# A change to a kernel

A Trainium2 kernel in Tile. Each change is traced through the code before it is run; then its result is given, and at the end why.

## The reference

~~~python
import math
import jax, jax.numpy as jnp
from jax import lax
import numpy as np
D_MODEL = 1024
BATCH = 1
SEQ = 512
DEPTH = 2
FOX_HEADS = 8
FOX_HEAD_DIM = 64
DIFF_HEADS = 4
DIFF_HEAD_DIM = 64
DIFF_V_DIM = 2 * DIFF_HEAD_DIM
FOX_WIDTH = FOX_HEADS * FOX_HEAD_DIM
DIFF_WIDTH = DIFF_HEADS * DIFF_V_DIM
MIX_WIDTH = FOX_WIDTH + DIFF_WIDTH
D_FF = 2816
Q_BLOCK = 128
ROPE_THETA = 10000.0
NORM_EPS = 1e-5
FFN_RES_WEIGHT = 0.5
IN_SPLITS = [FOX_WIDTH, FOX_WIDTH, FOX_WIDTH, FOX_HEADS,
             2 * DIFF_HEADS * DIFF_HEAD_DIM, 2 * DIFF_HEADS * DIFF_HEAD_DIM, DIFF_WIDTH]
IN_COLS = int(sum(IN_SPLITS))
IN_OFFSETS = [int(v) for v in np.cumsum(IN_SPLITS)[:-1]]
kernel_name = "hymba_fox_diffattn_macaron"
def _rmsnorm(x, gain):
    x32 = x.astype(jnp.float32)
    y = x32 * lax.rsqrt(jnp.mean(x32 * x32, axis=-1, keepdims=True) + NORM_EPS)
    return (y * gain.astype(jnp.float32)).astype(x.dtype)
def _swiglu(h, w_gate_up, w_down):
    g, u = jnp.split(h @ w_gate_up, 2, axis=-1)
    return (jax.nn.silu(g) * u) @ w_down
def _rope_tables(seq, dim):
    inv_freq = 1.0 / (ROPE_THETA ** (jnp.arange(0, dim, 2, dtype=jnp.float32) / dim))
    pos = jnp.arange(seq, dtype=jnp.float32)
    freqs = pos[:, None] * inv_freq[None, :]
    emb = jnp.concatenate([freqs, freqs], axis=-1)
    return jnp.cos(emb), jnp.sin(emb)
def _apply_rope(t, cos, sin):
    t32 = t.astype(jnp.float32)
    t1, t2 = jnp.split(t32, 2, axis=-1)
    rot = jnp.concatenate([-t2, t1], axis=-1)
    return (t32 * cos + rot * sin).astype(t.dtype)
def _causal_block_attention(q_f, k_f, v_f, cum_f, q_d, k_d, v_d, lam):
    B, Hf, S, Df = q_f.shape
    Hd, Dh = q_d.shape[1], q_d.shape[-1]
    Dv = v_d.shape[-1]
    nb = S // Q_BLOCK
    qf_blk = jnp.moveaxis(q_f.reshape(B, Hf, nb, Q_BLOCK, Df), 2, 0)
    cf_blk = jnp.moveaxis(cum_f.reshape(B, Hf, nb, Q_BLOCK), 2, 0)
    qd_blk = jnp.moveaxis(q_d.reshape(B, Hd, 2, nb, Q_BLOCK, Dh), 3, 0)
    k_pos = jnp.arange(S)
    scale_f = Df ** -0.5
    scale_d = Dh ** -0.5
    def one_block(args):
        qf, cf, qd, blk = args
        q_pos = blk * Q_BLOCK + jnp.arange(Q_BLOCK)
        causal = k_pos[None, :] <= q_pos[:, None]
        s_f = jnp.einsum('bhqd,bhkd->bhqk', qf, k_f).astype(jnp.float32) * scale_f
        s_f = s_f + cf[..., :, None] - cum_f[..., None, :]
        s_f = jnp.where(causal, s_f, -jnp.inf)
        p_f = jax.nn.softmax(s_f, axis=-1)
        o_f = jnp.einsum('bhqk,bhkd->bhqd', p_f.astype(v_f.dtype), v_f)
        s_d = jnp.einsum('bhcqd,bhckd->bhcqk', qd, k_d).astype(jnp.float32) * scale_d
        s_d = jnp.where(causal, s_d, -jnp.inf)
        p_d = jax.nn.softmax(s_d, axis=-1)
        a_d = p_d[:, :, 0] - lam * p_d[:, :, 1]
        o_d = jnp.einsum('bhqk,bhkd->bhqd', a_d.astype(v_d.dtype), v_d)
        return o_f, o_d
    o_f, o_d = lax.map(one_block, (qf_blk, cf_blk, qd_blk, jnp.arange(nb)))
    o_f = jnp.moveaxis(o_f, 0, 2).reshape(B, Hf, S, Df)
    o_d = jnp.moveaxis(o_d, 0, 2).reshape(B, Hd, S, Dv)
    return o_f, o_d
def _hybrid_mixer(h, w_in, forget_bias, lq1, lk1, lq2, lk2, subln, w_out, lambda_init):
    B, S, _ = h.shape
    proj = h @ w_in
    fq, fk, fv, ff, dq, dk, dv = jnp.split(proj, IN_OFFSETS, axis=-1)
    to_heads_f = lambda t: t.reshape(B, S, FOX_HEADS, FOX_HEAD_DIM).transpose(0, 2, 1, 3)
    q_f, k_f, v_f = to_heads_f(fq), to_heads_f(fk), to_heads_f(fv)
    log_f = jax.nn.log_sigmoid((ff + forget_bias).astype(jnp.float32))
    cum_f = jnp.cumsum(log_f.transpose(0, 2, 1), axis=-1)
    to_heads_d = lambda t: t.reshape(B, S, DIFF_HEADS, 2, DIFF_HEAD_DIM).transpose(0, 2, 3, 1, 4)
    cos, sin = _rope_tables(S, DIFF_HEAD_DIM)
    q_d = _apply_rope(to_heads_d(dq), cos, sin)
    k_d = _apply_rope(to_heads_d(dk), cos, sin)
    v_d = dv.reshape(B, S, DIFF_HEADS, DIFF_V_DIM).transpose(0, 2, 1, 3)
    lam = (jnp.exp(jnp.sum(lq1.astype(jnp.float32) * lk1.astype(jnp.float32)))
           - jnp.exp(jnp.sum(lq2.astype(jnp.float32) * lk2.astype(jnp.float32)))
           + lambda_init)
    o_f, o_d = _causal_block_attention(q_f, k_f, v_f, cum_f, q_d, k_d, v_d, lam)
    o_d = _rmsnorm(o_d, subln) * (1.0 - lambda_init)
    o_f = o_f.transpose(0, 2, 1, 3).reshape(B, S, FOX_WIDTH)
    o_d = o_d.transpose(0, 2, 1, 3).reshape(B, S, DIFF_WIDTH)
    return jnp.concatenate([o_f, o_d], axis=-1) @ w_out
def setup_inputs(seed: int = 0) -> dict:
    key = jax.random.key(seed)
    ks = jax.random.split(key, 20)
    nrm = lambda k, shape, fan_in: jax.random.normal(k, shape, jnp.float32) * fan_in ** -0.5
    gain = lambda k, shape: 1.0 + 0.02 * jax.random.normal(k, shape, jnp.float32)
    return {
        "x": jax.random.normal(ks[0], (BATCH, SEQ, D_MODEL), jnp.float32),
        "ffn1_norm": gain(ks[1], (DEPTH, D_MODEL)),
        "ffn1_w_gate_up": nrm(ks[2], (DEPTH, D_MODEL, 2 * D_FF), D_MODEL),
        "ffn1_w_down": nrm(ks[3], (DEPTH, D_FF, D_MODEL), D_FF),
        "mix_norm": gain(ks[4], (DEPTH, D_MODEL)),
        "w_in": nrm(ks[5], (DEPTH, D_MODEL, IN_COLS), D_MODEL),
        "forget_bias": jax.random.uniform(ks[6], (DEPTH, FOX_HEADS), jnp.float32, 1.0, 4.0),
        "lambda_q1": 0.1 * jax.random.normal(ks[7], (DEPTH, DIFF_HEAD_DIM), jnp.float32),
        "lambda_k1": 0.1 * jax.random.normal(ks[8], (DEPTH, DIFF_HEAD_DIM), jnp.float32),
        "lambda_q2": 0.1 * jax.random.normal(ks[9], (DEPTH, DIFF_HEAD_DIM), jnp.float32),
        "lambda_k2": 0.1 * jax.random.normal(ks[10], (DEPTH, DIFF_HEAD_DIM), jnp.float32),
        "diff_subln": gain(ks[11], (DEPTH, DIFF_V_DIM)),
        "w_out": nrm(ks[12], (DEPTH, MIX_WIDTH, D_MODEL), MIX_WIDTH),
        "ffn2_norm": gain(ks[13], (DEPTH, D_MODEL)),
        "ffn2_w_gate_up": nrm(ks[14], (DEPTH, D_MODEL, 2 * D_FF), D_MODEL),
        "ffn2_w_down": nrm(ks[15], (DEPTH, D_FF, D_MODEL), D_FF),
        "final_norm": gain(ks[16], (D_MODEL,)),
    }
def reference(x, ffn1_norm, ffn1_w_gate_up, ffn1_w_down, mix_norm, w_in, forget_bias,
              lambda_q1, lambda_k1, lambda_q2, lambda_k2, diff_subln, w_out,
              ffn2_norm, ffn2_w_gate_up, ffn2_w_down, final_norm):
    for layer in range(DEPTH):
        lambda_init = 0.8 - 0.6 * math.exp(-0.3 * layer)
        x = x + FFN_RES_WEIGHT * _swiglu(_rmsnorm(x, ffn1_norm[layer]),
                                         ffn1_w_gate_up[layer], ffn1_w_down[layer])
        x = x + _hybrid_mixer(_rmsnorm(x, mix_norm[layer]), w_in[layer], forget_bias[layer],
                              lambda_q1[layer], lambda_k1[layer], lambda_q2[layer],
                              lambda_k2[layer], diff_subln[layer], w_out[layer], lambda_init)
        x = x + FFN_RES_WEIGHT * _swiglu(_rmsnorm(x, ffn2_norm[layer]),
                                         ffn2_w_gate_up[layer], ffn2_w_down[layer])
    return _rmsnorm(x, final_norm)
_drawn_inputs = setup_inputs
def setup_inputs(seed=0):
    import zlib
    import numpy as np
    out = dict(_drawn_inputs(seed))
    spreads = {}
    factors = {'ffn1_norm': 4.097,
     'lambda_q2': 4.713,
     'diff_subln': 16.326,
     'ffn2_norm': 5.817,
     'final_norm': 8.139,
     'mix_norm': 2.762}
    for name, (base, spread) in spreads.items():
        noise = np.random.default_rng([zlib.crc32(name.encode()), seed]).standard_normal(out[name].shape)
        drawn = base * np.exp(spread * noise) if base else spread * noise
        out[name] = __import__('jax').numpy.asarray(drawn.astype(out[name].dtype))
    for name, factor in factors.items():
        out[name] = (out[name] * factor).astype(out[name].dtype)
    return out
~~~

## The kernel

This version passes the check below. Parts that the changes do not touch are left out, as marked.

~~~python
import math
from contextlib import ExitStack
import concourse.bass as bass
import concourse.tile as tile
from concourse import mybir
from concourse._compat import with_exitstack
F32 = mybir.dt.float32
F32R = mybir.dt.float32r
BF16 = mybir.dt.bfloat16
AF = mybir.ActivationFunctionType
ALU = mybir.AluOpType
AX = mybir.AxisListType
P = 128
S = 512
D = 1024
KT = D // P
KP = KT // 2
FF = 2816
DEPTH = 2
FOX_H = 8
# ... lines 21 to 27 stand in the diff
TARGET = [128, 238, 290, 344, 393, 490, 497, 522, 525, 552, 560, 590, 604, 616]
CHUNKS = (512, 512, 256, 512, 512, 512)
COL0 = [sum(CHUNKS[:i]) for i in range(len(CHUNKS))]
BLOCKS = ("11", "12", "21", "22")
B11, B21, B22, T1, T2, T3, T4 = range(7)
# ... lines 33 to 39 stand in the diff
def trunk(ctx, tc, xT, x, gains, gain_row, w_gu, w_dn, w_in, w_ff, w_out, fbias, lams, subln, consts, rope, out):
    nc = tc.nc
    act, dve, pool, pe, sp = nc.scalar, nc.vector, nc.gpsimd, nc.tensor, nc.sync
    const = ctx.enter_context(tc.tile_pool(name="const", bufs=1))
    sb = ctx.enter_context(tc.tile_pool(name="sb", bufs=1))
    sm = ctx.enter_context(tc.tile_pool(name="sm", bufs=4))
    ps = ctx.enter_context(tc.tile_pool(name="ps", bufs=1, space=bass.MemoryType.PSUM))
    dram = ctx.enter_context(tc.tile_pool(name="dram", bufs=2, space=bass.MemoryType.DRAM))
    turn = {}
    def nxt(key, n):
        i = turn.get(key, 0)
        turn[key] = i + 1
        return i % n
    def psum(tag, name=None):
        return ps.tile([P, S], F32, tag=tag, name=name or f"ps_{tag}", bufs=3 if tag == "a" else 5)
    def home(tag, shape, dt, name):
# ... lines 56 to 145 stand in the diff
        PARTS += [("u", c), ("d", c - 1)]
    PARTS.append(("d", NCH - 1))
    def part_order(kind, c):
        if kind == "u":
            return FIRST if c == 0 else STEADY
        return FINAL if c == NCH - 1 else STEADY
    xt_ = [None] * KP
    len_x = list(range(KP)) * DEPTH
    OUT_K = (4, 5, 6, 7, 0, 1, 2)
    for n in range(2 * DEPTH):
        l = n // 2
        if n % 2 == 1:
            for i in range(24 + len(OUT_K)):
                k = OUT_K[i - 24] if i >= 24 else None
                tag = MIX[i % 3] if i < 24 else None if k >= 4 else MIX[(i - 28) % 3]
                stream.append(plain(w_in[l, i] if i < 24 else w_out[l, k], f"R{(i + 1) % 3}", tag))
# ... lines 162 to 182 stand in the diff
        tag, w = ready.pop(0)
        now[0] = None if keep else tag
        return w
    gains_sb = const.tile([P, 7, KT], F32, name="gains_sb")
    ngains = const.tile([P, 7, KT], F32, name="ngains")
# ... lines 188 to 191 left out
    act.dma_start(out=gains_sb, in_=gains)
    act.activation(out=zero, in_=zero, func=AF.Silu)
    warm_ps = psum("b")
# ... lines 195 to 200 left out
    ones = const.tile([P, P], F32R, name="ones")
# ... lines 202 to 205 left out
    xs = [const.tile([P, D], F32, name=f"x{t}") for t in range(NB)]
    def first_consts():
        sp.dma_start(out=ident, in_=consts[:, 0:P])
        stage = home("s2", [P, 1024], F32, "stage")
        sp.dma_start(out=stage[:, 0:3 * P], in_=consts[:, P:4 * P])
# ... lines 211 to 214 left out
        pool.memset(eps_t, EPS)
        sp.dma_start(out=subln_sb, in_=subln)
        sp.dma_start(out=fb_sb, in_=fbias.partition_broadcast(P))
        for j in range(2):
            pool.memset(rf(pt3[j][:, 0:P]), 0.0)
    def refine(y, v, t):
        dve.tensor_tensor(out=t, in0=v, in1=y, op=ALU.mult)
        dve.tensor_tensor(out=t, in0=t, in1=y, op=ALU.mult)
        dve.tensor_scalar(out=t, in0=t, scalar1=-0.5, scalar2=1.5, op0=ALU.mult, op1=ALU.add)
# ... lines 224 to 254 stand in the diff
            o = e * S + half * 256
            hi, lo = xt_[kp][:, o:o + 256], xt_[kp][:, 2 * S + o:2 * S + o + 256]
            act.activation(out=hi, in_=src[:, e], func=AF.Copy, scale=g)
            dve.scalar_tensor_tensor(out=lo, in0=src[:, e], scalar=g, in1=rf(hi), op0=ALU.mult, op1=ALU.subtract)
    bt = {}
    def form_tiles(i, name):
        return home(f"XA{i}", [P, 2, 4, 256], F32R, name), home(f"XB{i}", [P, 2, 3, 256], F32R, name)
    def form(xf, f, ts):
        t, i = (xf[0], f) if f < 4 else (xf[1], f - 4)
        return t[:, 0, i, ts], t[:, 1, i, ts]
    def form_split(t, ws, i0, i1):
        split(ws, t[:, 0, i0:i1], t[:, 1, i0:i1])
    def prep_forms(n, half, kp, src=None):
        src = turn_x(half, kp) if src is None else src
        g = [gains_sb[:, n, 2 * kp + e:2 * kp + e + 1] for e in range(2)]
        ng = ngains[:, n, 2 * kp:2 * kp + 1]
        if half == 0:
            b = bt[kp] = t_tile([P, 2, 256], F32, "bt", kp)
            for e in range(2):
                act.activation(out=b[:, e], in_=src[:, e], func=AF.Copy, scale=g[e])
            xt_[kp] = form_tiles(kp, f"xf{kp}")
            form_split(xt_[kp][0], b, 0, 2)
            return
        b = bt.pop(kp)
        w = home(f"w{kp % 2}", [P, 5, 256], F32, "ws")
        act.activation(out=w[:, 0], in_=src[:, 1], func=AF.Copy, scale=g[1])
        dve.scalar_tensor_tensor(out=w[:, 1], in0=src[:, 0], scalar=ng, in1=b[:, 0], op0=ALU.mult, op1=ALU.add)
        dve.scalar_tensor_tensor(out=w[:, 3], in0=src[:, 0], scalar=ng, in1=w[:, 0], op0=ALU.mult, op1=ALU.add)
        rest(w, b[:, 1])
        form_split(xt_[kp][0], w[:, 0:2], 2, 4)
        form_split(xt_[kp][1], w[:, 2:5], 0, 3)
    def rest(w, b21):
        dve.scalar_tensor_tensor(out=w[:, 2], in0=w[:, 1], scalar=-1.0, in1=w[:, 0], op0=ALU.mult, op1=ALU.subtract)
        dve.scalar_tensor_tensor(out=w[:, 4], in0=w[:, 2], scalar=-1.0, in1=b21, op0=ALU.mult, op1=ALU.subtract)
    def mm3(p, lhs, rhs, start, stop, again=False):
        (lh, ll), (rh, rl) = lhs, rhs
# ... lines 291 to 315 stand in the diff
        r = (4 + 4 * c) % 6
        spots = {nm: [(r + 2 * i + p) % 6 for p in range(2)] for i, nm in enumerate(("p1", "p5", "u2"))}
        tl = {nm: [None, None] for nm in spots}
        hs = [[None, None], [None, None]]
        pa = banks("b", "ps_c")
        def keep(nm, p, src):
            t = tl[nm][p] = t_tile([P, S], F32, nm, spots[nm][p])
            act.copy(out=t[:, 0:cols], in_=src[:, 0:cols])
        def done(q, p):
            rc, nr = norm["rc"], norm["nr"]
            t1, t2 = p, 2 + p
            cs = slice(0, cols)
# ... lines 328 to 335 left out
            elif q == "2":
                dve.tensor_tensor(out=w("p1"), in0=own["b"][p][:, cs], in1=w("p1"), op=ALU.add)
                act.activation(out=w("p1"), in_=w("p1"), func=AF.Silu, scale=rc[:, t1:t1 + 1])
            elif q == "7":
                dve.tensor_tensor(out=w("p5"), in0=pa[p][:, cs], in1=w("p5"), op=ALU.add)
            elif q == "3":
                dve.tensor_tensor(out=w("u2"), in0=own["c"][p][:, cs], in1=w("u2"), op=ALU.add)
                norm["mark"] = act.activation(out=w("u2"), in_=w("u2"), func=AF.Silu, scale=rc[:, t2:t2 + 1])
            if q == "4":
                dve.scalar_tensor_tensor(out=w("p1"), in0=pa[p][:, cs], scalar=nr[:, t1:t1 + 1], in1=w("p1"),
                                         op0=ALU.mult, op1=ALU.mult)
                hs[0][p] = w("p1")
            if q == ("3" if order.index("3") > order.index("7") else "7"):
# ... lines 349 to 369 stand in the diff
        for kp in range(CHUNKS[c] // 256):
            def one(kp=kp):
                pj = [psum("ab"[j], "ps_t") for j in range(2)]
                for j in range(2):
                    for e in range(2):
                        for p in range(2):
                            o = (2 * kp + e) * P
                            pe.transpose(pj[j][:, e * 256 + p * P:e * 256 + (p + 1) * P], hs[j][p][:, o:o + P], ident)
                s1, s2 = [p.rearrange("p (e s) -> p e s", e=2) for p in pj]
                b = home(f"b{kp}", [P, 2, 256], F32, "hb")
                act.copy(out=b, in_=s1)
                w = home(f"w{kp}", [P, 5, 256], F32, "ws")
                act.copy(out=w[:, 0], in_=s2[:, 1])
                dve.tensor_tensor(out=w[:, 1], in0=b[:, 0], in1=s2[:, 0], op=ALU.subtract)
                dve.tensor_tensor(out=w[:, 3], in0=w[:, 0], in1=s2[:, 0], op=ALU.subtract)
                rest(w, b[:, 1])
                if where[kp][0] == "X":
                    f = form_tiles(where[kp][1], "hf")
                    parts = [(f[1], w[:, 2:5], 0, 3), (f[0], w[:, 0:2], 2, 4)]
                else:
                    t = home(where[kp], [P, 2, 7, 256], F32R, "hf")
                    f = t, t[:, :, 4:7]
                    parts = [(t, w, 2, 7)]
                yf.append(f)
                form_split(f[0], b, 0, 2)
                for p in parts:
                    form_split(*p)
            out_.append(one)
        return out_
    def down(c, order, after, yf, x_done):
        pa, own = banks("b", "ps_c"), {}
        kps = CHUNKS[c] // 256
        def upd(t, half, src, scale):
            xc = xs[t][:, half * S:(half + 1) * S]
            dve.scalar_tensor_tensor(out=xc, in0=src, scalar=scale, in1=xc, op0=ALU.mult, op1=ALU.add)
        def done(q, p):
# ... lines 406 to 408 left out
            elif q == "5":
                upd(t2, 1, own["c"][p], -0.5)
            elif q == "6":
                upd(t2, 0, pa[p], 0.5)
            elif q == "2":
                upd(t1, 0, own["b"][p], 0.5)
            elif q == "7":
                upd(t2, 1, pa[p], -0.5)
            elif q == "3":
# ... lines 418 to 452 stand in the diff
        tri_f = home("V1", [P, S], F32, "tri_f")
        side.update(rope=rt, lt=lt, tri_f=tri_f)
        with tc.issue_after(norm["mark"].ins):
            act.dma_start(out=rt, in_=rope)
# ... lines 457 to 464 stand in the diff
            xg.append((xk[:, o:o + S], xk[:, 2 * S + o:3 * S + o]))
        rope_t = [side["rope"][:, i] for i in range(2)]
        lt, tri_f = side["lt"], side["tri_f"]
        wf = lt[:, 6].rearrange("p (k h) -> p k h", h=FOX_H)
        tri = home("V2", [P, S], F32R, "tri")
        pg = [home(f"G{3 + i}", [P, 2048], F32, f"pg{i}") for i in range(2)]
# ... lines 471 to 474 left out
        def pm_tile():
            return pg[nxt("pm", 2)][:, 1280:1792]
# ... lines 477 to 517 left out
        def v_mm():
            pv = [psum(c) for c in V_BANKS]
            for b in range(4):
                wh, wl = next_w(2)
                for kk in range(2):
                    k = 2 * b + kk
                    sl = slice(kk * S, (kk + 1) * S)
                    xh, xl = xg[k]
                    for t in range(NB):
                        ts = slice(t * P, (t + 1) * P)
# ... lines 528 to 557 left out
        def gates():
# ... lines 559 to 573 left out
            m, a, e, r, s2, sr, sn = [zt[:, i] for i in range(7)]
# ... lines 575 to 603 left out
        def split_q(t):
            qkt = [home(f"XB{nxt('qk', KP)}", [P, 3, S], F32R, "qk") for _ in range(2)]
            q1 = [t[:, 2] for t in qkt]
            for m in range(2):
                own = slice(64 * m, 64 * m + 64)
# ... lines 609 to 641 left out
        def proj(name, first=False):
            res, wait = [], []
            for c in range(2):
                wh, wl = next_w(2 if name != ("f", 3) else 1 - c)
                p = psum("a")
                for k in range(KT):
                    sl = slice(k * P, (k + 1) * P)
                    mm3(p, (wh[:, sl], wl[:, sl]), xg[k], k == 0, k == KT - 1)
                    if wait and k == 3:
                        finish_norm()
                        evict(*wait.pop())
                    yield 3
                if first and c == 0:
                    nrm["dg"] = diag()
                    wait.append((name, c, p, res))
                else:
                    evict(name, c, p, res)
            qk[name] = res
        units = [("d", h) for h in range(DIFF_H)] + [("f", h) for h in range(FOX_H)]
# ... lines 661 to 672 left out
        def softmax_step(u, qb):
            kind, h = units[u]
            n = (qb + 1) * P
            st = sm.tile([P, 6], F32, tag="st", name="st", bufs=6)
            if kind == "d":
                q1, kk = qk[("d", h)]
                pm = []
                for m in range(2):
# ... lines 681 to 684 left out
                    act.activation(out=e[:, 0:n], in_=e[:, 0:n], func=AF.Exp, scale=-1.0, bias=st[:, m:m + 1],
                                   accum_out=st[:, 2 + m:3 + m])
# ... lines 687 to 693 left out
            else:
# ... lines 695 to 700 left out
                dve.tensor_tensor_reduce(out=e, in0=p[:, 0:n], in1=cbs[h][:, 0:n], op0=ALU.add, op1=ALU.min,
                                         scale=1.0, scalar=3.0e38, accum_out=st[:, 0:1])
# ... lines 703 to 733 left out
        def pv_step(u, kb):
# ... lines 735 to 738 left out
            th, tl, cols = pts.pop((u, kb))
            hs = slice(h * P, (h + 1) * P)
# ... lines 741 to 752 left out
            if kind == "d":
                o = os_[h // 2][:, h % 2]
                act.copy(out=o, in_=po)
                sq = t_tile([P, S], F32, "osq")
# ... lines 757 to 770 left out
            else:
                if h % 2 == 0:
                    fo["u"] = pm_tile()
                own = slice(64 * (h % 2), 64 * (h % 2) + 64)
# ... lines 775 to 781 left out
        def diff_norm():
# ... lines 783 to 793 left out
            def one(h):
# ... lines 795 to 807 left out
        def out_mm(p, g, half, k, first, last):
            (t, c), (wh, wl) = g, wo[k]
            ts = slice((2 * half + t) * P, (2 * half + t + 1) * P)
            oh, ol = ovt[k]
            sl = slice(c * S, (c + 1) * S)
            mm3(p, (oh[:, ts], ol[:, ts]), (wh[:, sl], wl[:, sl]), first, last)
        def out_add(p, g, half):
            t, c = g
            xc = xs[2 * half + t][:, c * S:(c + 1) * S]
            dve.tensor_tensor(out=xc, in0=p, in1=xc, op=ALU.add)
        po1 = {}
        def out_early():
            for i, k in enumerate(early):
                take_wo(k)
                for g in GROUPS[:3]:
                    if i == 0:
                        po1[g] = psum("a")
# ... lines 825 to 827 left out
            po1[g] = psum("b")
            for i, k in enumerate(early):
                out_mm(po1[g], g, 0, k, i == 0, False)
                yield 3
            take_wo(2)
            for g in GROUPS:
# ... lines 834 to 839 stand in the diff
            wo[3] = split(got, w3[:, 0], w3[:, 1])
            ensure(1)
# ... lines 842 to 845 left out
            po2 = {g: psum("a" if i < 3 else "b") for i, g in enumerate(GR2)}
# ... lines 847 to 849 left out
            for kp in range(KP):
# ... lines 851 to 860 left out
        def run(g):
            for _ in g:
                pass
        early = [4, 5, 6, 7, 0, 1]
        def filler():
# ... lines 866 to 873 left out
            for p_, n in ((proj(("d", 3)), 3), (proj(("f", 0)), 3)):
                for _ in range(n):
                    yield next(p_)
                next(gt)
                yield from p_
            yield from fox_v()
# ... lines 880 to 886 stand in the diff
            while done[0] < n:
                w = next(fill, None)
                if w is None:
                    return
                done[0] += w
        fill_to(LEAD)
        target = [LEAD] + TARGET
        for s in range(4 * len(units) + 5 + LAG):
# ... lines 895 to 910 left out
            if 0 <= v < len(units):
                pv_step(v, kb)
            pace(3)
        while later:
            later.pop(0)()
        run(fill)
# ... lines 917 to 1042 stand in the diff
    c[i, i] = 1.0
    c[:, P:2 * P] = np.where(i[None, :] <= i[:, None], 0.0, 1e30)
    c[:, 2 * P:2 * P + S] = (np.arange(S)[None, :] >= i[:, None]).astype(np.float32)
# ... lines 1046 to 1050 left out
def kernel(**inp):
# ... lines 1052 to 1106 left out
    aps = [nc.dram_tensor(n, v.shape, mybir.dt.from_np(v.dtype), kind="ExternalInput").ap()
           for n, v in arrays.items()]
    aps.append(nc.dram_tensor("out", (S, D), F32, kind="ExternalOutput").ap())
# ... lines 1110 to 1114 left out
~~~

## The check

Each version is built for the chip and then run in the instruction-level simulator with its race detector on. The run must end, and the outputs must be finite and agree with the reference within bounds. A version can fail by a data race, a semaphore race, a deadlock, NaN or inf, wrong values, a read of memory that it has not written, or a refusal by the build. The simulator fills memory that was never written with NaN and refuses most reads of bytes that still belong to an earlier tile. Tile gives a tile its slot at its first write; tiles of one tag take their slots in the order in which the code first writes them, while other ready work may be reordered; a deadlock over slots is found when the kernel is built. The race detector takes semaphore waits and drains, with what follows from them, as order. Queue order serves between TensorE's matmuls and transposes, except in the row-tile case below; on another engine it does not order a compute instruction's write after an earlier compute instruction's read, whatever the distance. It also counts as data races, when nothing orders them, two engines on one PSUM bank and 32-partition quadrant, reads included; two matmuls from different row tiles of one tiling mode into one bank and quadrant; and two Pool instructions in which different Q7 cores both read or both write the same 16 partitions, the cores being counted from each operand's start partition. A wait on an engine's compute instruction covers its earlier compute instructions. Most reads of SBUF or PSUM bytes last written under another tensor's name are refused, padding included.

## Change 1, to the kernel above

~~~diff
--- before.py
+++ after.py
@@ -21,7 +21,7 @@
 DIFF_H = 4
 NB = S // P
 EPS = 1e-5
-WARM = 10
+WARM = 18
 V_BANKS = "aaab"
 LAG = 1
 LEAD = 70
@@ -33,7 +33,7 @@
 XFORM = {"1": B11, "2": B21, "3": B22, "4": T4, "5": T1, "6": T2, "7": T3}
 STEADY = "1562734"
 FIRST = "1256374"
-FINAL = "1267453"
+FINAL = "1265734"
 def rf(t):
     return t.bitcast(F32)
 @with_exitstack
@@ -56,90 +56,105 @@
         return sb.tile(shape, dt, tag=tag, name=name, bufs=1)
     def t_tile(shape, dt, name, i=None):
         return home(f"t{nxt('t', 6) if i is None else i}", shape, dt, name)
+    step = [1024]
     def split(src, hi, lo):
         act.copy(out=hi, in_=src)
         dve.tensor_tensor(out=lo, in0=src, in1=rf(hi), op=ALU.subtract)
+        return hi, lo
+    def split_w(src, hi, lo):
+        w = min(step[0], src.shape[-1])
+        for o in range(0, src.shape[-1], w):
+            split(src[:, o:o + w], hi[:, o:o + w], lo[:, o:o + w])
         return hi, lo
     def ring_tile(tag, cols):
         g = home(tag, [P, 2, 1024], F32R, "wg")
         return g[:, 0, :cols], g[:, 1, :cols]
     def raw_tile(tag, cols, src):
         t = home(tag, [P, 1024], F32, "raw")
-        sp.dma_start(out=t[:, :cols], in_=src)
+        w = min(step[0], cols)
+        for o in range(0, cols, w):
+            sp.dma_start(out=t[:, o:o + w], in_=src[:, o:o + w])
         return t[:, :cols]
     RING = ("G4", "G3", "G2", "G0", "G1")
     MIX = ("G1", "G2", "G0")
     stream = []
-    def forms(order, groups, cols, where, down, ring0):
-        raw, sums = {}, {}
-        def blk(b, h):
-            if (b, h) not in raw:
-                tag, src = where(b, h)
-                raw[b, h] = raw_tile(tag, cols, src)
-            return raw[b, h]
-        def add(out_, a, b):
-            dve.tensor_tensor(out=out_, in0=a, in1=b, op=ALU.add)
-            return out_
-        def five(h):
-            if ("5", h) not in sums:
-                s = home("s0" if down else f"s{h}", [P, 1024], F32, "fs")[:, :cols]
-                sums["5", h] = add(s, blk("21", h), blk("22", h))
-            return sums["5", h]
-        def six(h):
-            if ("6", h) not in sums:
-                s5 = five(h)
-                s = home("s1", [P, 1024], F32, "fs")[:, :cols] if down else s5
-                sums["6", h] = add(s, s5, blk("11", h))
-            return sums["6", h]
-        def source(f, h):
-            if f == "5":
-                return five(h)
+    busy = set()
+    def forms(order, groups, cols, where, ring0):
+        raw = {}
+        keys = [(f, h) for f in order for h in range(groups)]
+        if order == FIRST:
+            keys[:2 * groups] = [(f, h) for h in range(groups) for f in order[:2]]
+        seen = set()
+        last = {"11": ("2", "6"), "12": ("3",), "22": ("4",), "5": ("5", "6"), "7": ("7",)}
+        def get(b, h, must=True):
+            if (b, h) in raw:
+                return raw[b, h]
+            tag = where(b, h)[0]
+            if tag in busy:
+                assert not must, (tag, b, h)
+                return None
+            busy.add(tag)
+            if b in "57":
+                one, two = {"5": ("21", "22"), "7": ("11", "21")}[b]
+                t = raw_tile(tag, cols, where(one, h)[1])
+                pool.dma_start(out=t, in_=where(two, h)[1], accum_op=ALU.add)
+            else:
+                t = raw_tile(tag, cols, where(b, h)[1])
+            raw[b, h] = t
+            return t
+        uses = {"1": "11", "2": "12", "5": "5", "6": "5", "3": "12", "7": "7", "4": "22"}
+        def make(f, h, tag):
+            src = get(uses[f], h)
             if f == "6":
-                return six(h)
-            if f == "3":
-                s = six(h)
-                return add(s, s, blk("12", h))
-            if f == "7":
-                six(h)
-                return add(blk("11", h), blk("11", h), blk("21", h))
-            return blk({"1": "11", "2": "12", "4": "22"}[f], h)
-        uses = {"1": ("11",), "2": ("12",), "5": ("21", "22"), "6": ("11", "21", "22"), "3": ("12",), "7": ("11", "21"),
-                "4": ("22",)}
+                src = get("11", h)
+                dve.tensor_tensor(out=src, in0=get("5", h), in1=src, op=ALU.add)
+            w = split_w(src, *ring_tile(tag, cols))
+            seen.add((f, h))
+            if f in "26" and ("2", h) in seen and ("6", h) in seen:
+                dve.tensor_tensor(out=raw["12", h], in0=raw["12", h], in1=raw["11", h], op=ALU.add)
+            for b, fs in last.items():
+                if f in fs and all((g, h) in seen for g in fs):
+                    busy.discard(where(b, h)[0])
+            return w
         i = ring0
-        for f in order:
-            for h in range(groups):
-                tag = RING[i % 5]
-                i += 1
-                stream.append((tag, lambda f=f, h=h: [blk(b, h) for b in uses[f]],
-                               lambda f=f, h=h, tag=tag: split(source(f, h), *ring_tile(tag, cols))))
+        for f, h in keys:
+            tag = RING[i % 5]
+            i += 1
+            stream.append((tag, 9 if f in "57" else 6, lambda f=f, h=h: get(uses[f], h, False),
+                           lambda f=f, h=h, tag=tag: make(f, h, tag)))
         return i
     def gu_units(n, c, order, i):
         groups = 2 if CHUNKS[c] == 512 else 1
         base = sum(8 if w == 512 else 4 for w in CHUNKS[:c])
-        tags = {("11", 0): "R0", ("11", 1): "R1", ("21", 0): "R2", ("22", 0): "V0", ("21", 1): "V1",
-                ("22", 1): "V2", ("12", 0): "V3", ("12", 1): "V4"}
-        return forms(order, groups, 1024,
-                     lambda b, h: (tags[b, h], w_gu[n, base + BLOCKS.index(b) * groups + h]), False, i)
+        tags = {("11", 0): "R0", ("11", 1): "R1", ("7", 0): "R2", ("22", 0): "V0", ("7", 1): "V1",
+                ("22", 1): "V2", ("12", 0): "V3", ("12", 1): "V4", ("5", 0): "s0", ("5", 1): "s1"}
+        return forms(order, groups, 1024, lambda b, h: (
+            tags.get((b, h)), w_gu[n, base + BLOCKS.index(b) * groups + h] if b in BLOCKS else None), i)
     def dn_units(n, c, order, i):
         cols = CHUNKS[c] // 256 * 512
         base = sum(CHUNKS[:c]) // 256 * 4 * 512
-        tags = {"11": "R0", "21": "R1", "22": "R2", "12": "V0"}
+        tags = {"11": "s2", "7": "R2", "22": "V0", "12": "V3", "5": "s0"}
         def where(b, h):
-            o = base + BLOCKS.index(b) * cols
-            return tags[b], w_dn[n, o * P:(o + cols) * P].rearrange("(p s) -> p s", p=P)
-        return forms(order, 1, cols, where, True, i)
+            src = None
+            if b in BLOCKS:
+                o = base + BLOCKS.index(b) * cols
+                src = w_dn[n, o * P:(o + cols) * P].rearrange("(p s) -> p s", p=P)
+            return tags.get(b), src
+        return forms(order, 1, cols, where, i)
     def plain(src, raw_tag, tag):
         got = []
         def need():
-            if not got:
+            if not got and raw_tag not in busy:
+                busy.add(raw_tag)
                 got.append(raw_tile(raw_tag, 1024, src))
         def make():
             need()
+            busy.discard(raw_tag)
             if tag is None:
                 w = xt_[len_x.pop(0)]
                 return split(got[0], w[:, 0:1024], w[:, 1024:2048])
             return split(got[0], *ring_tile(tag, 1024))
-        return tag, need, make
+        return tag, 3, need, make
     NCH = len(CHUNKS)
     PARTS = [("u", 0)]
     for c in range(1, NCH):
@@ -162,21 +177,22 @@
         r = 0
         for kind, c in PARTS:
             r = (gu_units if kind == "u" else dn_units)(n, c, part_order(kind, c), r)
-    ready = []
+    ready, running = [], []
     pos = [0]
     live = set()
     now = [None]
     def ensure(n):
         while len(ready) < n and pos[0] < len(stream):
-            tag, _, make = stream[pos[0]]
+            tag, _, _, make = stream[pos[0]]
             if tag in live:
                 return
             pos[0] += 1
             if tag is not None:
                 live.add(tag)
             ready.append((tag, make()))
-            for _, need, _ in stream[pos[0]:pos[0] + 2]:
-                need()
+            for i, (_, early, need, _) in enumerate(stream[pos[0]:pos[0] + 9]):
+                if i < early and running:
+                    need()
     def next_w(ahead=4, keep=False):
         live.discard(now[0])
         ensure(1 + ahead)
@@ -224,31 +240,34 @@
         dve.tensor_tensor(out=y, in0=y, in1=t, op=ALU.mult)
     norm = {}
     def squares(half):
-        if half == 0:
+        if "ss" not in norm:
             norm["ss"] = sm.tile([P, NB], F32, tag="ss", name="ss", bufs=2)
         for t in (2 * half, 2 * half + 1):
             sq = home("s2", [P, 1024], F32, "sq")
             act.activation(out=sq, in_=xs[t], func=AF.Square, accum_out=norm["ss"][:, t:t + 1])
-    def rms():
+    def rms(ss=None):
         st = sm.tile([P, 4, NB], F32, tag="nst", name="nst", bufs=2)
         v, t, rc, nr = [st[:, i] for i in range(4)]
-        dve.tensor_scalar(out=v, in0=norm["ss"], scalar1=1.0 / D, scalar2=EPS, op0=ALU.mult, op1=ALU.add)
+        dve.tensor_scalar(out=v, in0=norm.pop("ss") if ss is None else ss, scalar1=1.0 / D, scalar2=EPS,
+                          op0=ALU.mult, op1=ALU.add)
         act.activation(out=rc, in_=v, func=AF.Sqrt)
         dve.reciprocal(out=rc, in_=rc)
         refine(rc, v, t)
         dve.tensor_scalar(out=nr, in0=rc, scalar1=-1.0, scalar2=None, op0=ALU.mult)
         norm["rc"], norm["nr"] = rc, nr
-    def turn_x(half, kp):
-        p = psum("ab"[nxt("turn", 2)], "ps_t")
+    def turn_x(half, kp, tag=None):
+        p = psum(tag or "ab"[nxt("turn", 2)], "ps_t")
         for e in range(2):
             for j in range(2):
                 k = 2 * kp + e
                 pe.transpose(p[:, e * 256 + j * P:e * 256 + (j + 1) * P],
                              xs[2 * half + j][:, k * P:(k + 1) * P], ident)
         return p.rearrange("p (e s) -> p e s", e=2)
+    opened = set()
     def prep_plain(n, half, kp, src=None):
         src = turn_x(half, kp) if src is None else src
-        if half == 0:
+        if kp not in opened:
+            opened.add(kp)
             xt_[kp] = home(f"XA{kp}", [P, 4 * S], F32R, f"XA{kp}")
         for e in range(2):
             g = gains_sb[:, n, 2 * kp + e:2 * kp + e + 1]
@@ -291,25 +310,23 @@
         pe.matmul(p, lh, rh, start=start, stop=False, skip_group_check=again)
         pe.matmul(p, lh, rl, start=False, stop=False, skip_group_check=again)
         pe.matmul(p, ll, rh, start=False, stop=stop, skip_group_check=again)
-    def product(q, units, per, cols, xf, pp, p_done, unit_done):
+    def product(q, h, per, cols, xf, pp, p_done):
         f = XFORM[q]
         start, again = q in "125", q in "6743"
         kps = len(xf)
-        for h in range(units):
-            wh, wl = next_w()
-            for p in range(2):
-                ts = slice(p * P, (p + 1) * P)
-                for i in range(per):
-                    kp = h * per + i
-                    sl = slice(i * cols, (i + 1) * cols)
-                    mm3(pp[p][:, 0:cols], form(xf[kp], f, ts), (wh[:, sl], wl[:, sl]),
-                        start and kp == 0, kp == kps - 1, again)
-                if h == units - 1:
-                    p_done(q, p)
-            unit_done()
+        wh, wl = next_w()
+        for p in range(2):
+            ts = slice(p * P, (p + 1) * P)
+            for i in range(per):
+                kp = h * per + i
+                sl = slice(i * cols, (i + 1) * cols)
+                mm3(pp[p][:, 0:cols], form(xf[kp], f, ts), (wh[:, sl], wl[:, sl]),
+                    start and kp == 0, kp == kps - 1, again)
+            if (h + 1) * per == kps:
+                p_done(q, p)
     def banks(tag, name):
         return [psum(tag, name) for p in range(2)]
-    def gate_up(c, order, after, xf):
+    def gate_up(c, order, after):
         cols = CHUNKS[c]
         units = 2 if cols == 512 else 1
         own = {}
@@ -349,21 +366,20 @@
                 dve.scalar_tensor_tensor(out=w("p5"), in0=w("p5"), scalar=nr[:, t2:t2 + 1], in1=w("u2"),
                                          op0=ALU.mult, op1=ALU.mult)
                 hs[1][p] = w("p5")
-        def behind():
-            if after:
-                after.pop(0)()
-        for q in order:
+        keys = [(q, h) for q in order for h in range(units)]
+        if order == FIRST:
+            keys[:2 * units] = [(q, h) for h in range(units) for q in order[:2]]
+        for i, (q, h) in enumerate(keys):
             if q == "2":
-                own["b"] = pp = banks("b", "ps_2")
+                pp = own["b"] = own.get("b") or banks("b", "ps_2")
             elif q in "53":
-                if own.get("c") is None:
-                    own["c"] = banks("a", "ps_5")
-                pp = own["c"]
+                pp = own["c"] = own.get("c") or banks("a", "ps_5")
             else:
                 pp = pa
-            product(q, units, KP // units, cols, xf, pp, done, behind)
-        while after:
-            behind()
+            product(q, h, KP // units, cols, list(xt_), pp, done)
+            for f in after.pop(i, ()):
+                f()
+        assert not after
         return hs
     def turn_h(c, hs, where, yf):
         out_ = []
@@ -418,35 +434,32 @@
                 upd(t2, 0, own["c"][p], 0.5)
             else:
                 upd(t1, 1, pa[p], -0.5)
-        def behind():
-            if after:
-                after.pop(0)()
-        for q in order:
+        for i, q in enumerate(order):
             if q == "2":
-                own["b"] = pp = banks("b", "ps_2")
+                pp = own["b"] = banks("b", "ps_2")
             elif q in "53":
-                if own.get("c") is None:
-                    own["c"] = banks("a", "ps_5")
-                pp = own["c"]
+                pp = own["c"] = own.get("c") or banks("a", "ps_5")
             else:
                 pp = pa
-            product(q, 1, kps, S, yf, pp, done, behind)
+            product(q, 0, kps, S, yf, pp, done)
+            for f in after.pop(i, ()):
+                f()
             x_done(q)
-        while after:
-            behind()
     def ffn(pieces, x_done):
         hs, yf = {}, {}
         def turned(c):
             yf[c] = []
-            return turn_h(c, hs.pop(c), (("X", 2), ("X", 3)) if c == NCH - 1 else ("y0", "y1"), yf[c])
+            fs = turn_h(c, hs.pop(c), (("X", 2), ("X", 3)) if c == NCH - 1 else ("y0", "y1"), yf[c])
+            return {1 + i: [f] for i, f in enumerate(fs)}
         for kind, c in PARTS:
             order = part_order(kind, c)
             if kind == "u":
-                hs[c] = gate_up(c, order, pieces if c == 0 else turned(c - 1), list(xt_))
+                hs[c] = gate_up(c, order, pieces if c == 0 else turned(c - 1))
             else:
-                after = turned(NCH - 1) if c == NCH - 2 else []
+                after = turned(NCH - 1) if c == NCH - 2 else {}
                 down(c, order, after, yf.pop(c), x_done if c == NCH - 1 else lambda q: None)
     side = {}
+    LENT = ("s0", "s1", "s2", "V0", "V1", "V2", "V3", "V4")
     def mixer_loads(l):
         rt = home("V4", [P, 2, S], F32, "rope")
         lt = t_tile([P, 7, 64], F32, "lt")
@@ -457,8 +470,9 @@
             act.dma_start(out=lt[:, 0:4], in_=lams[l:l + 1].partition_broadcast(P))
             act.dma_start(out=lt[:, 6], in_=w_ff[l])
             act.dma_start(out=tri_f, in_=consts[:, 2 * P:2 * P + S])
-    def mixer(l, n_next):
+    def mixer(l, n_next, mid):
         lam_init = 0.8 - 0.6 * math.exp(-0.3 * l)
+        busy.update(LENT)
         xg = []
         for k in range(KT):
             xk, o = xt_[k // 2], (k % 2) * S
@@ -834,6 +848,7 @@
                 out_mm(po1[g], g, 0, 2, False, False)
                 yield 3
         def out_rest():
+            busy.difference_update(LENT)
             got = home("R2", [P, 1024], F32, "raw")
             sp.dma_start(out=got, in_=w_out[l, 3])
             w3 = home("G3", [P, 2, 1024], F32R, "wg")
@@ -880,7 +895,11 @@
             for j in range(1, 4):
                 yield from proj(("f", j))
             yield from out_early()
-        run(proj(("d", 0), first=True))
+        head = proj(("d", 0), first=True)
+        for _ in range(KT // 2):
+            next(head)
+        mid()
+        run(head)
         fill = filler()
         done = [0]
         def fill_to(n):
@@ -917,126 +936,140 @@
         out_rest()
     last_ = {}
     def tail(q):
+        gr, st = last_.get("gr"), last_.get("st")
+        def cols(c):
+            return slice(c * S, (c + 1) * S)
         def sq(t, c):
-            j = home("s2", [P, S], F32, "sq")
-            act.activation(out=j, in_=xs[t][:, c * S:(c + 1) * S], func=AF.Square, accum_out=last_["st", t][:, c:c + 1])
-        def gained(t, c):
-            pool.tensor_tensor(out=xs[t][:, c * S:(c + 1) * S], in0=xs[t][:, c * S:(c + 1) * S],
-                               in1=last_["gr"][:, c * S:(c + 1) * S], op=ALU.mult)
-        def finish(t):
-            st = last_["st", t]
-            v, r, w = st[:, 2:3], st[:, 3:4], st[:, 4:5]
-            dve.tensor_tensor(out=w, in0=st[:, 0:1], in1=st[:, 1:2], op=ALU.add)
+            j = t_tile([P, S], F32, "sq")
+            act.activation(out=j, in_=xs[t][:, cols(c)], func=AF.Square, accum_out=st[:, c, t:t + 1])
+        def finish(t0, early):
+            ts = slice(t0, t0 + 2)
+            w, r, v = st[:, 2, ts], st[:, 3, ts], st[:, 4, ts]
+            dve.tensor_tensor(out=w, in0=st[:, 0, ts], in1=st[:, 1, ts], op=ALU.add)
             act.activation(out=r, in_=w, func=AF.Sqrt, scale=1.0 / D, bias=last_["eps"])
             dve.tensor_scalar(out=v, in0=w, scalar1=1.0 / D, scalar2=EPS, op0=ALU.mult, op1=ALU.add)
             dve.reciprocal(out=r, in_=r)
-            dve.scalar_tensor_tensor(out=w, in0=v, scalar=r, in1=r, op0=ALU.mult, op1=ALU.mult)
+            dve.tensor_tensor(out=w, in0=v, in1=r, op=ALU.mult)
+            dve.tensor_tensor(out=w, in0=w, in1=r, op=ALU.mult)
             dve.tensor_scalar(out=w, in0=w, scalar1=-0.5, scalar2=1.5, op0=ALU.mult, op1=ALU.add)
             dve.tensor_tensor(out=r, in0=r, in1=w, op=ALU.mult)
-            for c in range(2):
-                xc = xs[t][:, c * S:(c + 1) * S]
-                if c == 1:
-                    act.activation(out=xc, in_=xc, func=AF.Copy, scale=r)
-                else:
-                    dve.scalar_tensor_tensor(out=xc, in0=xc, scalar=r, in1=last_["gr"][:, 0:S],
-                                             op0=ALU.mult, op1=ALU.mult)
-                sp.dma_start(out=out[t * P:(t + 1) * P, c * S:(c + 1) * S], in_=xc)
+            for t in (t0, t0 + 1):
+                for c in (1, 0):
+                    xc = xs[t][:, cols(c)]
+                    if c == early:
+                        act.activation(out=xc, in_=xc, func=AF.Copy, scale=r[:, t - t0:t - t0 + 1])
+                    else:
+                        dve.scalar_tensor_tensor(out=xc, in0=xc, scalar=r[:, t - t0:t - t0 + 1], in1=gr[:, cols(c)],
+                                                 op0=ALU.mult, op1=ALU.mult)
+                    sp.dma_start(out=out[t * P:(t + 1) * P, cols(c)], in_=xc)
+        def early_half(t, c):
+            sq(t, c)
+            pool.tensor_tensor(out=xs[t][:, cols(c)], in0=xs[t][:, cols(c)], in1=gr[:, cols(c)], op=ALU.mult)
         if q == "1":
             gr = last_["gr"] = home("XA0", [P, D], F32, "gr")
             sp.dma_start(out=gr, in_=gain_row.partition_broadcast(P))
+            last_["st"] = sm.tile([P, 5, NB], F32, tag="fst", name="fst", bufs=1)
             with tc.issue_after(norm["mark"].ins):
                 act.activation(out=zero, in_=zero, func=AF.Sqrt)
             eps_z = last_["eps"] = sm.tile([P, 1], F32, tag="nlam", name="eps_z", bufs=1)
             dve.tensor_scalar(out=eps_z, in0=zero, scalar1=EPS, scalar2=None, op0=ALU.add)
-            for t_ in range(NB):
-                last_["st", t_] = sm.tile([P, 6], F32, tag="st", name="st", bufs=6)
+        elif q == "6":
+            for t in (0, 1):
+                early_half(t, 0)
+        elif q == "7":
+            for t in (2, 3):
+                early_half(t, 1)
+        elif q == "3":
+            for t in (2, 3):
+                sq(t, 0)
+            finish(2, 1)
         elif q == "4":
-            for t_ in range(2):
-                for c in (0, 1):
-                    sq(t_, c)
-                gained(t_, 1)
-            for t_ in range(2):
-                finish(t_)
-        elif q == "5":
-            for t_ in (2, 3):
-                sq(t_, 1)
-                gained(t_, 1)
+            for t in (0, 1):
+                sq(t, 1)
+            finish(0, 0)
+    held = []
+    def to_next(prep, first, q):
+        if q == "1":
+            opened.clear()
+            first()
+        elif q == "6":
+            for kp in (0, 1):
+                prep(0, kp, None)
         elif q == "3":
-            for t_ in (2, 3):
-                sq(t_, 0)
-                finish(t_)
-    def to_forms(n):
-        def f(q):
-            if q == "6":
-                for kp in range(2):
-                    prep_forms(n, 0, kp)
-        return f
-    def to_plain(n, l):
-        def f(q):
-            if q == "1":
-                mixer_loads(l)
-            elif q == "6":
-                for kp in range(2):
-                    prep_plain(n, 0, kp)
-            elif q == "5":
-                held[:] = [turn_x(0, kp) for kp in (2, 3)]
-                squares(0)
-        return f
-    held = []
-    def ahead(n):
+            held[:] = [turn_x(1, 2, "a"), turn_x(1, 3, "b")]
+        elif q == "4":
+            for kp in (0, 1):
+                prep(1, kp, turn_x(1, kp, "b"))
+    def rest_of(prep):
+        s1 = [turn_x(0, kp, "a") for kp in (2, 3)]
         for kp in (2, 3):
-            prep_forms(n, 0, kp)
+            prep(0, kp, s1[kp - 2])
+    def second_rest(prep):
+        for kp in (2, 3):
+            prep(1, kp, held.pop(0))
+    def sums():
         squares(0)
-    def second(n):
-        def a(kps, last):
-            for kp in kps:
-                prep_forms(n, 1, kp)
-            if last:
-                squares(1)
-                rms()
-        return [lambda: a((0, 1), False), lambda: a((2, 3), True)]
+        squares(1)
+        rms()
     xf = home("y0", [P, KP, 2, S], F32, "xin")
     def load_xt(half, kp):
         hs = slice(half * 256, half * 256 + 256)
         sp.dma_start(out=xf[:, kp, :, hs], in_=xT[:, kp, :, hs])
+    pool.tensor_scalar(out=ngains, in0=gains_sb, scalar1=-1.0, scalar2=None, op0=ALU.mult)
     load_xt(0, 0)
+    step[0] = 512
+    ensure(1)
     load_xt(0, 1)
-    ensure(1)
+    ensure(2)
+    step[0] = 1024
+    for kp in (0, 1):
+        prep_forms(0, 0, kp, xf[:, kp, :, 0:256])
     load_xt(0, 2)
     load_xt(0, 3)
-    pool.tensor_scalar(out=ngains, in0=gains_sb, scalar1=-1.0, scalar2=None, op0=ALU.mult)
-    ensure(2)
+    ensure(4)
+    for kp in (2, 3):
+        prep_forms(0, 0, kp, xf[:, kp, :, 0:256])
     for kp in range(KP):
         load_xt(1, kp)
-    ensure(4)
-    for t_ in range(NB):
-        sp.dma_start(out=xs[t_], in_=x[t_ * P:(t_ + 1) * P, :])
     first_consts()
-    for kp in range(KP):
-        prep_forms(0, 0, kp, xf[:, kp, :, 0:256])
-    def first_second():
-        for kp in range(KP):
+    running.append(True)
+    def first_forms(kps):
+        for kp in kps:
             prep_forms(0, 1, kp, xf[:, kp, :, 256:512])
-        squares(0)
-        squares(1)
-        rms()
-    pieces = [first_second]
+    def first_rms():
+        acc = t_tile([P, S], F32, "acc", 5)
+        for k in range(KT):
+            src = xf[:, k // 2, k % 2, :]
+            sq = acc if k == 0 else home(f"b{k % 2}", [P, S], F32, "sq")
+            act.activation(out=sq, in_=src, func=AF.Square)
+            if k:
+                dve.tensor_tensor(out=acc, in0=acc, in1=sq, op=ALU.add)
+        p = psum("a")
+        for b in range(NB):
+            pe.matmul(p[:, b:b + 1], acc[:, b * P:(b + 1) * P], rf(ones[:, 0:1]), start=True, stop=True)
+        rms(p[:, 0:NB])
+    def load_x():
+        for t in range(NB):
+            sp.dma_start(out=xs[t], in_=x[t * P:(t + 1) * P, :])
+    pieces = {0: [lambda: first_forms((0, 1))], 1: [lambda: first_forms((2, 3)), first_rms], 6: [load_x]}
     for l in range(DEPTH):
         n = 3 * l + 1
-        ffn(pieces, to_plain(n, l))
-        for kp in (2, 3):
-            prep_plain(n, 0, kp, held.pop(0))
-        for kp in range(KP):
-            prep_plain(n, 1, kp)
-        squares(1)
-        rms()
-        mixer(l, n + 1)
+        plain_ = lambda half, kp, src, n=n: prep_plain(n, half, kp, src)
+        forms_ = lambda half, kp, src, n=n: prep_forms(n + 1, half, kp, src)
+        nforms_ = lambda half, kp, src, n=n: prep_forms(n + 2, half, kp, src)
+        ffn(pieces, lambda q, l=l: to_next(plain_, lambda: mixer_loads(l), q))
+        second_rest(plain_)
+        def mid():
+            rest_of(plain_)
+            sums()
+        mixer(l, n + 1, mid)
+        pieces = {0: [lambda: [forms_(1, kp, None) for kp in (0, 1)]],
+                  1: [lambda: [forms_(1, kp, None) for kp in (2, 3)], lambda: squares(1), rms]}
         if l < DEPTH - 1:
-            ffn(second(n + 1), to_forms(n + 2))
-            ahead(n + 2)
-            pieces = second(n + 2)
+            ffn(pieces, lambda q: to_next(nforms_, lambda: None, q))
+            pieces = {0: [lambda f=nforms_: rest_of(f)], 1: [lambda f=nforms_: second_rest(f), sums]}
         else:
-            ffn(second(n + 1), tail)
+            ffn(pieces, tail)
 def _consts(np):
     c = np.zeros((P, P + 640), np.float32)
     i = np.arange(P)
~~~

### Trace

1. The hunks in order.
   - `WARM` goes from 10 to 18.
   - `FINAL` becomes "1265734".
   - Weights: `split_w` and `step` cut loads. `busy` guards raw tags. Blocks "5" and "7" come from an SP load plus a Pool `accum_op` DMA. "6" is summed into raw 11 and "3" into raw 12. Lookahead grows to 9 units.
   - `squares`/`rms` share `norm["ss"]` by pop. `turn_x` takes a PSUM tag. `opened` decides who creates `XA{kp}`.
   - `product` does one unit. `gate_up` and `down` run `after` dictionaries by index.
   - The mixer takes `mid` and lends `LENT`.
   - The tail uses one `fst` tile. `to_next`, `held`, `first_rms` and `load_x` reorder the seams.

2. Does the weight algebra still hold? "5" is 21+22 and "7" is 11+21, both from DRAM, so neither is hurt by in-place sums. "6" runs `out=src, in0=get("5", h), in1=src`, so raw 11 becomes 5+11. "1" precedes "6" in all three orders. When both "2" and "6" are seen, raw 12 gains raw 11, after the split that read 12; "3" then uses 11+21+22+12, as before. In `FINAL`, "6" fetches "5" first and "5" later splits the unchanged tile. The sums agree.

3. Is the accumulate DMA legal and ordered? The Trainium skill's DMA page gives accumulation to SWDGE only and warns that an accumulate beside another access of the same bytes loses writes unless the earlier semaphore is waited on. It is on `pool`, F32 to F32, and both DMAs write one tile `t`, a write-after-write that Tile orders by a semaphore. Closed.

4. Can `assert not must` fire? That needs a later unit to take a tag before an earlier one, or a unit to be made while the mixer has its tag in `busy` through `LENT`.
   - s0/s1 serve only "5", V0/V2 only 22, V3/V4 only 12; same look-ahead per type and in stream order, so no inversion.
   - R0 and R1 mix plain (early 3) and block 11 (early 6). The last plains, i=24..30, use R1,R2,R0,R1,R2,R0,R1. After i=25, gate-up unit 0 is at index 5 and wants R0, but i=26 holds it. After i=26 frees R0, i=29 at index 2 takes it first. After i=27 frees R1, i=30 at index 2 takes it. No inversion.
   - R2 in `out_rest` is taken outside `busy`. Block ("7",0) is the eleventh unit of the part, index 10, beyond the window of 9 when the last plain goes.
   - V and s tags are in `LENT` until `out_rest`; `proj(("f", 3))` asks `1 - c` ahead, so no gate-up unit is made by it in the mixer. `take_wo` is left out.

5. Does `FINAL` respect the running sums? `pa` collects 1,6,7,4 and `own["c"]` collects 5,3; both sequences survive. Printed updates: "2" ends t1 half 0; "5" and "7" end t2 half 1; "6" and "3" end t2 half 0; "4" ends t1 half 1.
   `to_next`: "6" turns rows 0-1, kp 0,1 (columns 0-511), finished at "2". "3" turns rows 2-3, kp 2,3, finished at "7". "4" turns rows 2-3, kp 0,1, finished at "3". `rest_of` comes after "4". All reads follow their updates.
   Tail: "6" squares then gains half 0 of t=0,1; "7" half 1 of t=2,3; `finish(2, 1)` and `finish(0, 0)` gain only the other half. Each `st` column is written before `finish` reads it.

6. PSUM slots: a has 3, b has 5. At "3" of the last `down`: `own["c"]` 2 a plus held 1 a; `pa` 2, `own["b"]` 2 and held 1 make 5 b. At "4" `pa` 2, held 1 and the two b turns are 5 again, `own["b"]` being already read. In the next `gate_up`: `pa` 2, held 1, then `own["b"]` 2, again 5; `rest_of` needs 2 a beside the held one, 3. In `mid`: projection 1 a plus 2. Each fits with earlier readers able to finish.

7. Is a t slot overwritten before its transposes? u1: r=8%6=2, p1 in t2,t3, p5 in t4,t5. Chunk 2 has 7 keys, r=0, so p5 goes to t2,t3 at index 1 and possibly the sixth product to t4,t5 at index 2 (lines left out), while turns of u1 come after indices 1 and 2. Does this lock? The keep waits for the transposes. Those need only u1's finished tiles, one a slot beside `own["c"]` and one b slot beside `pa`; their evictions go to b and w homes. The second turn waits only for the first. No edge returns to the keep, so other ready work passes it. For the two-unit chunks in `STEADY` order p5 is kept at index 3, after their turns.

8. Start-up. `keys` and the stream use the same interleave (1,0),(2,0),(1,1),(2,1). Units (1,0),(2,0) need only half-0 forms of kp 0,1; (1,1) at index 2 needs kp 2,3. Half-1 forms, needed by (5,0) at index 4, are done by index 1. In later FFNs `rest_of` at 0 and `second_rest` at 1 meet the same deadlines, and `list(xt_)` is taken per product, so a new tile is seen.

9. `first_rms`: acc in t5; `bt` uses t0..t3; u0's p1 takes t4,t5 at index 2, after the matmuls at index 1. Four `start=True` matmuls share a bank in separate columns. The Trainium skill's PSUM page says `first_mm` clears bits, not data; nothing accumulates later, so the four columns stand. VectorE reads [P,4] from one PSUM input. fp32 operands match. `rc` exists before "2" ends at index 3. `load_x` at 6 precedes d0, the first printed use of `xs`.

10. Mixer head. `second_rest(plain_)` opens XA2 and XA3 before `mixer` builds `xg`, so the slices name the new tiles; `rest_of` in `mid` finds kp in `opened` and fills half 0. Four `next` calls run k=0..3, which read XA0, XA1 only, filled at "6" and "4". `sums` precedes `diag()` and the first `finish_norm`. Whether left-out mixer set-up reads `norm["rc"]` earlier is not visible. `mixer_loads` takes V4 and V1, last used by u5.

11. `norm["ss"]`: popped in `rms`, recreated by the next `squares`. After the mixer, `squares(1), rms` relies on a left-out `squares(0)` in `out_rest`, which the removed `second` relied on too. s2 is used by `squares` only where no down unit is in the window.

12. Weighing: no fault follows from the printed lines. The riskiest access is the accumulate into a raw tile, closed by Tile's ordering of two writers of one tile; next is the chunk-2 t-slot reuse, closed by the transposes not depending on the keep. The left-out mixer lines leave some doubt. The version is expected to pass.

Verdict before the run: it passes the check (chance of passing: 75 in 100).

### Result

The version passed the check. It also gave the right result on a Trainium2 chip.

## Why change 1 passed

A near version gave wrong values:

~~~text
output 0 (1, 512, 1024): relative error 6.358e-01 (under 2e-2 is asked for); farthest at (0, 502, 495): -5.109047889709473 for 21.881277084350586
~~~

From that version to this one:

~~~diff
--- before.py
+++ after.py
@@ -1068,5 +1068,5 @@
         if l < DEPTH - 1:
             ffn(pieces, lambda q: to_next(nforms_, lambda: None, q))
-            pieces = {0: [lambda: rest_of(nforms_)], 1: [lambda: second_rest(nforms_), sums]}
+            pieces = {0: [lambda f=nforms_: rest_of(f)], 1: [lambda f=nforms_: second_rest(f), sums]}
         else:
             ffn(pieces, tail)
~~~

The likeliest break was the seam between layers. `pieces` is built at the end of layer 0's loop body, but its entries run in layer 1, when `gate_up` calls `f()` from `after.pop(i, ())`. By then the loop top has rebound `nforms_`.

A Python lambda looks up a free name when called, while a default argument is evaluated at definition. That rule is the language's, seen in the code; no skill page is involved. `lambda f=nforms_: rest_of(f)` keeps layer 0's function, whose `n=n` holds 1, so `prep_forms` gets row 3. The near version's bare `nforms_` resolves to layer 1's function, n = 4, hence row 6.

So `rest_of` and `second_rest` scaled kp 2 and 3, columns 512 to 1023, with row 6, while kp 0 and 1 had row 3 from `to_next`, called inside layer 0. Row 6 exists in `[P, 7, KT]`, so values stay finite: relative error 6.358e-01, no NaN. Row 6 is likely `final_norm` (factor 8.139 against 4.097); the packing is left out.

The bare names in `mid`, in the `forms_` pieces and in `to_next` are safe because they run in the iteration that made them.

The trace in hindsight. The forecast was right, but no step tested the near version's fault. Step 8 came closest: it checked when the forms arrive, not which gain row a deferred lambda passes. Its "In later FFNs `rest_of` at 0 and `second_rest` at 1" is false: of the three later FFNs only layer 1's first does so; the two second FFNs queue `forms_`. Its deadlines, indices 2 and 4, recount correctly.

Step 12 named the accumulate DMA as riskiest, leaving the layer seam out.

Steps 4, 7, 10 and 11 leaned on left-out lines (`take_wo`, the keeps, mixer set-up, the earlier `squares(0)`). The pass settles those doubts for the check, and the right result on a chip shows no harm there.

To carry over. When a change queues lambdas in one loop iteration and runs them in the next, check each free name for rebinding in between, and whether a default argument fixes its value; check the gain row as well as the timing.
